# A change to a kernel

A Trainium2 kernel in Tile for eight cores. Each change is traced through the code before it is run; then its result is given, and at the end why.

## The inputs

From the reference program:

~~~python
D_MODEL = 1024
BATCH = 1
SEQ = 512
DEPTH = 2
HEAD_DIM = 64
N_HEADS_A = D_MODEL // (2 * HEAD_DIM)
N_HEADS_B = D_MODEL // (2 * HEAD_DIM)
N_KV_B = N_HEADS_B // 4
N_HEADS_C = D_MODEL // HEAD_DIM
WINDOW_B = 128
DILATION_PAIRS = ((128, 1), (512, 4), (2048, 16))
BLOCK = 128
D_FF = 4 * D_MODEL
EPS = 1e-6
EVEN_IN_WIDTH = 3 * N_HEADS_A * HEAD_DIM + N_HEADS_B * HEAD_DIM + 2 * N_KV_B * HEAD_DIM
EVEN_MIX_WIDTH = (N_HEADS_A + N_HEADS_B) * HEAD_DIM
ODD_IN_WIDTH = 3 * N_HEADS_C * HEAD_DIM + N_HEADS_C
ODD_MIX_WIDTH = N_HEADS_C * HEAD_DIM
kernel_name = "hybrid_dilated_swa_sink_fox_sqrelu"
_drawn_inputs = setup_float32
def setup_float32(seed: int = 0) -> dict:
    key = jax.random.key(0)
    ks = jax.random.split(key, 18)
    n_even = (DEPTH + 1) // 2
    n_odd = DEPTH // 2
    d = D_MODEL
    def nrm(k, shape, fan_in):
        return jax.random.normal(k, shape, jnp.float32) * fan_in ** -0.5
    def gain(k, shape):
        return 1.0 + 0.02 * jax.random.normal(k, shape, jnp.float32)
    return {
        "x": jax.random.normal(ks[0], (BATCH, SEQ, d), jnp.float32),
        "g_mix": gain(ks[1], (DEPTH, d)),
        "g_mlp": gain(ks[2], (DEPTH, d)),
        "w_in_even": nrm(ks[3], (n_even, d, EVEN_IN_WIDTH), d),
        "a_q_gain": gain(ks[4], (n_even, HEAD_DIM)),
        "a_k_gain": gain(ks[5], (n_even, HEAD_DIM)),
        "b_q_gain": gain(ks[6], (n_even, HEAD_DIM)),
        "b_k_gain": gain(ks[7], (n_even, HEAD_DIM)),
        "b_sinks": 0.5 * jax.random.normal(ks[8], (n_even, N_HEADS_B), jnp.float32),
        "w_out_even": nrm(ks[9], (n_even, EVEN_MIX_WIDTH, d), EVEN_MIX_WIDTH),
        "w_in_odd": nrm(ks[10], (n_odd, d, ODD_IN_WIDTH), d),
        "b_forget": jax.random.uniform(ks[11], (n_odd, N_HEADS_C), jnp.float32, 2.0, 6.0),
        "c_q_gain": gain(ks[12], (n_odd, HEAD_DIM)),
        "c_k_gain": gain(ks[13], (n_odd, HEAD_DIM)),
        "w_out_odd": nrm(ks[14], (n_odd, ODD_MIX_WIDTH, d), ODD_MIX_WIDTH),
        "w_up": nrm(ks[15], (DEPTH, d, D_FF), d),
        "w_down": nrm(ks[16], (DEPTH, D_FF, d), D_FF),
    }
def setup_float32(seed=0):
    import zlib
    import numpy as np
    out = dict(_drawn_inputs(seed))
    spreads = {}
    factors = {'g_mix': 4.632,
     'a_q_gain': 8.0,
     'a_k_gain': 8.0,
     'b_q_gain': 8.0,
     'b_k_gain': 8.0,
     'c_q_gain': 8.0,
     'c_k_gain': 8.0,
     'b_sinks': 64.0}
    for name, (base, spread) in spreads.items():
        noise = np.random.default_rng([zlib.crc32(name.encode()), seed]).standard_normal(out[name].shape)
        drawn = base * np.exp(spread * noise) if base else spread * noise
        out[name] = __import__('jax').numpy.asarray(drawn.astype(out[name].dtype))
    for name, factor in factors.items():
        out[name] = (out[name] * factor).astype(out[name].dtype)
    return out
def setup_inputs():
    return {k: jnp.asarray(v).astype(jnp.bfloat16) for k, v in setup_float32(0).items()}
~~~

## The kernel

This version passes the check below.

~~~python
import math
import numpy as np
import ml_dtypes
from concourse import bass, mybir
ALL = ("core_a", "core_b", "hbm")
F32 = mybir.dt.float32
BF = mybir.dt.bfloat16
FP = mybir.dt.float16
FR = mybir.dt.float32r
ALU = mybir.AluOpType
AF = mybir.ActivationFunctionType
EPS = 1e-6
NEG = -1.0e30
BIG = 3.0e38
def input_shard_spec():
    return {
        "g_mlp": (None, ALL),
        "w_out_even": (None, None, ALL),
        "w_out_odd": (None, None, ALL),
        "w_up": (None, None, ALL),
        "w_down": (None, ALL, None),
    }
def _tables():
    p = np.arange(128)[:, None]
    ta = np.full((8, 128, 512), NEG, np.float32)
    tb = np.full((8, 128, 256), NEG, np.float32)
    da = 384 + p - np.arange(512)[None, :]
    db = 128 + p - np.arange(256)[None, :]
    mult = np.zeros(da.shape)
    mult += (da >= 0) & (da <= 128)
    mult += (da >= 0) & (da % 4 == 0) & (da <= 512)
    mult += (da >= 0) & (da % 16 == 0) & (da <= 2048)
    ok = mult > 0
    okb = (db >= 0) & (db < 128)
    slopes = 2.0 ** (-8.0 * np.arange(1, 17) / 16)
    for c in range(8):
        ta[c][ok] = (np.log(np.maximum(mult, 1)) - slopes[8 + c] * da)[ok]
        tb[c][okb] = (-slopes[c] * db)[okb]
    return ta, tb
def _consts():
    c = np.zeros((128, 896), np.float32)
    c[:, 0:128] = np.eye(128)
    c[0:64, 128:192] = 1.0
    c[64:128, 192:256] = 1.0
    q, k = np.arange(128)[:, None], np.arange(128)[None, :]
    c[:, 256:384] = np.where(k > q, NEG, 0.0)
    c[:, 384:512] = np.where(q <= k, 1.0, 0.0)
    c[:, 512:896] = 1.0
    return c.astype(ml_dtypes.bfloat16)
def kernel(tc, ins, outs):
    nc = tc.nc
    out = outs[0]
    ta_np, tb_np = _tables()
    ta_d = nc.inline_tensor(ta_np, name="tab_a")
    tb_d = nc.inline_tensor(tb_np, name="tab_b")
    cst_d = nc.inline_tensor(_consts(), name="cst")
    G = [list(range(8))]
    with tc.sbuf_pool(name="sb", bufs=1) as sb, tc.psum_pool(name="ps", bufs=1) as ps:
        def T(shape, dt, name):
            return sb.tile(shape, dt, name=name)
        def W(shape, dt, tag, bufs):
            return sb.tile(shape, dt, name=tag, tag=tag, bufs=bufs)
        def mm():
            return ps.tile([128, 512], F32, name="mm", tag="mm", bufs=3)
        def sc():
            return ps.tile([128, 512], F32, name="sc", tag="sc", bufs=3)
        def tp(dt=BF):
            return ps.tile([128, 8, 128], dt, name="sc", tag="sc", bufs=3)
        def sm():
            return ps.tile([128, 512], F32, name="sm", tag="sm", bufs=2)
        x = ins["x"][0]
        xt = W([128, 4, 1024], BF, "big", 1)
        cst = T([128, 896], BF, "cst")
        rows = T([16, 128], BF, "rows")
        nc.sync.dma_start(out=rows[0:8, :], in_=ins["g_mix"][0].rearrange("(a b) -> a b", a=8))
        nc.scalar.dma_start(out=cst[:, 0:256], in_=cst_d[:, 0:256])
        for t in range(2):
            nc.scalar.dma_start(out=xt[:, t, :], in_=x[t * 128:(t + 1) * 128, :])
        nc.scalar.preload_act_table_set("natural_log_exp_and_others")
        pid = nc.sync.partition_id()
        ident = cst[:, 0:128]
        bdones = cst[:, 128:256]
        maskneg = cst[:, 256:384]
        trione = cst[:, 384:896]
        w0 = W([128, 8, 384], BF, "win", 1)
        we = ins["w_in_even"][0].rearrange("(kt p) n -> p kt n", p=128)
        kv = nc.s_assert_within(pid >> 2, 0, 1, skip_runtime_bounds_check_because="the core index is below 8")
        def load_w0(*sl):
            for lo, off in sl:
                nc.sync.dma_start(out=w0[:, :, lo:lo + 64], in_=we[:, :, bass.ds(off, 64)])
        load_w0((0, pid * 64), (64, pid * 64 + 1536), (128, pid * 64 + 512), (192, kv * 64 + 2048))
        for t in range(2, 4):
            nc.sync.dma_start(out=xt[:, t, :], in_=x[t * 128:(t + 1) * 128, :])
        load_w0((256, pid * 64 + 1024), (320, kv * 64 + 2176))
        rows2 = T([16, 128], BF, "rows2")
        nc.gpsimd.dma_start(out=rows2[0:2, :], in_=ins["g_mlp"][:, :])
        for r, (a, b) in enumerate((("a_q_gain", "b_q_gain"), ("a_k_gain", "b_k_gain"))):
            nc.gpsimd.dma_start(out=rows2[3 + r:4 + r, 0:64], in_=ins[a][:, :])
            nc.gpsimd.dma_start(out=rows2[3 + r:4 + r, 64:128], in_=ins[b][:, :])
        for r, a in enumerate(("c_q_gain", "c_k_gain")):
            nc.gpsimd.dma_start(out=rows2[5 + r:6 + r, :].rearrange("a (o n) -> a o n", o=2), in_=ins[a][:, :].rearrange("a (o n) -> a o n", o=1).to_broadcast([1, 2, 64]))
        TA = T([128, 512], F32, "TA")
        TB = T([128, 256], F32, "TB")
        sinkr = T([128, 1], BF, "sinkr")
        nc.sync.dma_start(out=rows2[2:3, :], in_=ins["g_mix"][1:2, bass.ds(pid * 128, 128)])
        nc.sync.dma_start(out=sinkr[:], in_=ins["b_sinks"][:, bass.ds(pid, 1)].partition_broadcast(128).rearrange("p a b -> p (a b)"))
        nc.sync.dma_start(out=TA[:], in_=ta_d[bass.ds(pid, 1)].rearrange("a p k -> (a p) k"))
        nc.sync.dma_start(out=TB[:], in_=tb_d[bass.ds(pid, 1)].rearrange("a p k -> (a p) k"))
        xc = T([128, 4, 128], BF, "xc")
        nc.sync.dma_start(out=xc[:], in_=x[:, bass.ds(pid * 128, 128)].rearrange("(t p) d -> p t d", p=128))
        wo0 = T([128, 8, 128], BF, "wo0")
        woe = ins["w_out_even"][0]
        for i in range(2):
            nc.sync.dma_start(out=wo0[i * 64:(i + 1) * 64], in_=woe[i * 512:(i + 1) * 512, :].rearrange("(r p) n -> p r n", p=64))
        wu, wd = [], []
        def load_mlp(l):
            u = T([128, 8, 512], BF, "wu0") if l == 0 else W([128, 8, 512], BF, "big", 1)
            d = T([128, 4, 1024], BF, "wd0") if l == 0 else W([128, 4, 1024], BF, "big2", 1)
            wu.append(u)
            wd.append(d)
            us_, ds_ = ins["w_up"][l].rearrange("(kt p) n -> p kt n", p=128), ins["w_down"][l].rearrange("(kt p) n -> p kt n", p=128)
            nu, nd = (8, 1) if l == 0 else (2, 1)
            return [(u[:, i:i + nu, :], us_[:, i:i + nu, :]) for i in range(0, 8, nu)] + \
                [(d[:, i:i + nd, :], ds_[:, i:i + nd, :]) for i in range(0, 4, nd)]
        later = []
        def feed(ap):
            if later:
                dst, src = later.pop(0)
                nc.gpsimd.tensor_copy(dst[:, 0, 0:1], ap)
                nc.sync.dma_start(out=dst, in_=src)
        first = load_mlp(0)
        nc.sync.dma_start(out=first[0][0], in_=first[0][1])
        nc.sync.dma_start(out=cst[:, 256:896], in_=cst_d[:, 256:896])
        epsb = T([128, 1], F32, "epsb")
        nc.vector.memset(epsb[:], EPS)
        eps2b = T([128, 1], F32, "eps2b")
        nc.vector.memset(eps2b[:], EPS * EPS)
        eps8 = T([8, 128], BF, "eps8")
        nc.vector.memset(eps8[:], EPS * 64.0 / 1024.0)
        wz = T([128, 256], BF, "wz")
        nc.vector.memset(wz[:], 0.0)
        onesc = T([128, 1], BF, "onesc")
        nc.vector.memset(onesc[:], 1.0)
        ones8 = T([8, 128], F32, "ones8")
        nc.vector.memset(ones8[:], 1.0)
        NH, HT = 2, 256
        yall = [[T([128, 8, HT], FP, f"yall{l}{h}") for h in range(NH)] for l in range(2)]
        x1all = [[T([128, 8, HT], BF, f"x1all{l}{h}") for h in range(NH)] for l in range(2)]
        prt = [[T([128, 8, HT], BF, f"prt{l}{h}") for h in range(NH - l)] for l in range(2)]
        ss1 = [[T([8, HT], F32, f"ss1_{l}{h}") for h in range(NH)] for l in range(2)]
        x2all = [T([128, 8, HT], FP, f"x2all{h}") for h in range(NH)]
        ss2 = [T([8, HT], F32, f"ss2_{h}") for h in range(NH)]
        oall = T([128, 2, 8, 128], BF, "oall")
        prc = [T([128, 8, 128], BF, f"prc{c}") for c in range(2)]
        oac = [T([128, 8, 128], BF, f"oac{c}") for c in range(2)]
        shared = [t[:] for t in (*yall[0], *yall[1], *x1all[0], *x1all[1], *prt[0], *prt[1],
                                 *ss1[0], *ss1[1], *x2all, *ss2, oall, *prc, *oac)]
        with tc.collective(replica_groups=G, shared_outs=shared, sems=len(shared)) as cc:
            sems = iter(cc.sems)
            def bcast(dst, src, **kw):
                s = next(sems)
                inc = cc.remote_dma_broadcast_einops(dst[:], src[:], remote_sem=s, **kw)
                cc.wait_inc(s, inc, acquire=[dst[:]])
            wh = T([128, 8, 384], FP, "wh")
            wl = T([128, 8, 256], FP, "wl")
            gc = T([128, 16], F32, "gc")
            gsm = T([128, 3, 8], F32, "gsm")
            gt = T([128, 2, 8], F32, "gt")
            gq = T([128, 2], F32, "gq")
            nsink = T([128, 1], F32, "nsink")
            bdr = T([128, 128], FR, "bdr")
            ident16 = T([128, 128], FP, "ident16")
            xres = [T([128, HT], F32, f"xres{h}") for h in range(NH)]
            xg = [T([128, HT], F32, f"xg{h}") for h in range(NH)]
            def gains_first():
                gp = tp()
                nc.tensor.transpose(gp[:, 0, 0:8], rows[0:8, :], ident[0:8, 0:8])
                nc.vector.tensor_copy(gsm[:, 2, :], gp[:, 0, 0:8])
                nc.vector.tensor_scalar(gt[:, 0, :], gsm[:, 2, :], 2097153.0, None, ALU.mult)
                nc.vector.tensor_tensor(gt[:, 1, :], gt[:, 0, :], gsm[:, 2, :], ALU.subtract)
                nc.vector.tensor_tensor(gsm[:, 0, :], gt[:, 0, :], gt[:, 1, :], ALU.subtract)
                nc.vector.tensor_tensor(gsm[:, 1, :], gsm[:, 2, :], gsm[:, 0, :], ALU.subtract)
            def fold():
                for m in range(2):
                    for kt in range(8):
                        cs = slice(m * 128, m * 128 + 128)
                        nc.vector.tensor_scalar(wh[:, kt, cs], w0[:, kt, cs], gsm[:, 0, kt:kt + 1], None, ALU.mult)
                        if kt == 7:
                            nc.vector.tensor_scalar(wl[:, kt, cs], w0[:, kt, cs], gsm[:, 1, kt:kt + 1], None, ALU.mult)
                        elif kt >= 5:
                            nc.gpsimd.tensor_scalar(wl[:, kt, cs], w0[:, kt, cs], gsm[:, 1, kt:kt + 1], None, ALU.mult)
                        else:
                            nc.scalar.activation(wl[:, kt, cs], w0[:, kt, cs], AF.Copy, scale=gsm[:, 1, kt:kt + 1])
                for kt in range(8):
                    last = nc.vector.tensor_scalar(wh[:, kt, 256:384], w0[:, kt, 256:384], gsm[:, 2, kt:kt + 1], None, ALU.mult)
                return last
            def gains_rest():
                gp = tp()
                nc.tensor.transpose(gp[:, 0, 0:7], rows2[0:7, :], ident[0:7, 0:7])
                nc.vector.tensor_copy(gc[:, 8:15], gp[:, 0, 0:7])
                nc.vector.tensor_scalar(gq[:], gc[:, 11:15:2], 0.125, None, ALU.mult)
                nc.vector.tensor_scalar(nsink[:], sinkr[:], -1.0, None, ALU.mult)
            def residual(h):
                r = tp()
                for i in range(2):
                    nc.tensor.transpose(r[:, i, :], xc[:, 2 * h + i, :], ident)
                nc.vector.tensor_copy(xres[h][:], r[:, 0:2, :])
                nc.scalar.activation(xg[h][:], xres[h][:], AF.Copy, scale=gc[:, 8:9])
            qT = [T([128, 512], (F32, FP)[l], f"qT{l}") for l in range(2)]
            kT = [T([128, 512], (F32, FP)[l], f"kT{l}") for l in range(2)]
            V = [T([128, 4, 128], FP, f"V{l}") for l in range(2)]
            rst0 = [T([128, 2], F32, f"rst{h}") for h in range(NH)]
            e0 = [T([128, 2], BF, f"e0{h}") for h in range(NH)]
            ncum = T([128, 2, 512], F32, "ncum")
            lhi = T([128, 4, 2], BF, "lhi")
            llo = T([128, 4, 2], BF, "llo")
            xT0w = W([128, 4, 1024], BF, "big2", 1)
            xT0 = [xT0w[:, 2 * h:2 * h + 2, :].rearrange("p a (k t) -> p (a k) t", t=HT) for h in range(NH)]
            marks = {}
            def prep_t(h):
                for g in range(2):
                    p = tp()
                    for i in range(2):
                        for k in range(4):
                            nc.tensor.transpose(p[:, 2 * k + i, :], xt[:, 2 * h + i, (4 * g + k) * 128:(4 * g + k + 1) * 128], ident)
                        yield
                    dst = xT0[h][:, 4 * g:4 * g + 4, :]
                    src = p[:].rearrange("p (k i) t -> p k (i t)", k=4)
                    if g == 0 or h == 1:
                        nc.vector.tensor_copy(dst, src)
                    else:
                        nc.scalar.copy(dst, src)
            def prep_s(h):
                ssx = T([128, 2], F32, f"ssx{h}")
                for i in range(2):
                    t = 2 * h + i
                    junk = W([128, 8, HT], BF, "snd", 2)[:, 0:4, :].rearrange("p a b -> p (a b)")
                    if i == 1:
                        nc.scalar.activation(junk, xt[:, t, :], AF.Square, accum_out=ssx[:, i:i + 1])
                    else:
                        nc.vector.tensor_tensor_reduce(junk, xt[:, t, :], xt[:, t, :], 1.0, 0.0, ALU.mult, ALU.add, ssx[:, i:i + 1])
                nc.vector.tensor_scalar(e0[h][:], ssx[:], EPS / 16.0, 64.0 * EPS * EPS, ALU.mult, ALU.add)
                nc.scalar.activation(rst0[h][:], ssx[:], AF.Ln, bias=epsb[:], scale=1.0 / 1024)
                nc.scalar.activation(rst0[h][:], rst0[h][:], AF.Exp, scale=-0.5)
            def qkv(l, h, xT, w):
                nv = 128 if l == 0 else 130
                qk = [mm(), mm()]
                vv = mm()
                sq = W([128, 512], FR, "sq", 2)
                rs = W([128, 512], F32, "rs", 2)
                hs = slice(2 * h, 2 * h + 2)
                v3 = vv[:, 0:2 * nv].rearrange("p (i n) -> p i n", i=2)
                if l == 1:
                    sb8 = T([8, HT], BF, f"sb8{h}")
                    rv = T([128, 2], F32, f"rv{h}")
                    nc.gpsimd.tensor_copy(sb8[:], ss2[h][:])
                def proj(m):
                    n = 0
                    for pi, wp in enumerate(w):
                        for kt in range(8):
                            nc.tensor.matmul(qk[m][:, 0:HT], wp[:, kt, m * 128:(m + 1) * 128], xT[:, kt, :],
                                             start=kt == 0 and pi == 0, stop=kt == 7 and pi == len(w) - 1)
                            n += 1
                            if n % 4 == 0:
                                yield
                    nc.scalar.activation(sq[:, m * HT:(m + 1) * HT], qk[m][:, 0:HT], AF.Square)
                def vals():
                    for i in range(2):
                        for kt in range(8):
                            nc.tensor.matmul(vv[:, i * nv:(i + 1) * nv], xT[:, kt, i * 128:(i + 1) * 128], w[0][:, kt, 256:256 + nv], start=kt == 0, stop=kt == 7)
                        yield
                    if l == 0:
                        for i in range(2):
                            nc.vector.tensor_scalar(V[0][:, 2 * h + i, :], v3[:, i, :], rst0[h][:, i:i + 1], None, ALU.mult)
                def norm(m):
                    ms = sm()
                    cs = slice(m * HT, (m + 1) * HT)
                    nc.tensor.matmul(ms[:, 0:HT], bdr[:], sq[:, cs], start=True, stop=False)
                    if l == 0:
                        for i in range(2):
                            nc.tensor.matmul(ms[:, i * 128:(i + 1) * 128], e0[h][:, i:i + 1].to_broadcast([128, 128]), ident, start=False, stop=i == 1)
                    else:
                        nc.tensor.matmul(ms[:, 0:HT], eps8[:], sb8[:], start=False, stop=True)
                    nc.scalar.activation(rs[:, cs], ms[:, 0:HT], AF.Ln, bias=eps2b[:] if l == 1 else 0.0, scale=1.0 / 64)
                    marks[l, h, m] = nc.scalar.activation(rs[:, cs], rs[:, cs], AF.Exp, scale=-0.5)
                    if m == 0:
                        nc.vector.scalar_tensor_tensor(qT[l][:, h * HT:(h + 1) * HT], qk[0][:, 0:HT], gq[:, l:l + 1], rs[:, 0:HT], ALU.mult, ALU.mult)
                    else:
                        nc.vector.scalar_tensor_tensor(kT[l][:, h * HT:(h + 1) * HT], qk[1][:, 0:HT], gc[:, 12 + 2 * l:13 + 2 * l], rs[:, HT:512], ALU.mult, ALU.mult)
                def gate_rs():
                    rp = sm()
                    for i in range(2):
                        nc.tensor.matmul(rp[:, i:i + 1], ss2[h][:, i * 128:(i + 1) * 128], ones8[:, 0:1], start=True, stop=True)
                    nc.scalar.activation(rv[:], rp[:, 0:2], AF.Ln, bias=epsb[:], scale=1.0 / 1024)
                    nc.scalar.activation(rv[:], rv[:], AF.Exp, scale=-0.5)
                def gate_vals():
                    z = T([128, 2, 2], F32, f"z{h}")
                    for i in range(2):
                        nc.vector.scalar_tensor_tensor(z[:, i, :], v3[:, i, 128:130], rv[:, i:i + 1], bfr[:], ALU.mult, ALU.add)
                    az = T([128, 2, 2], F32, f"az{h}")
                    nc.vector.scalar_tensor_tensor(az[:], z[:], -1.0, z[:], ALU.mult, ALU.min)
                    nc.scalar.activation(az[:], az[:], AF.Exp)
                    nc.scalar.activation(az[:], az[:], AF.Ln, bias=1.0)
                    lf = T([128, 2, 2], F32, f"lf{h}")
                    nc.vector.scalar_tensor_tensor(lhi[:, hs, :], z[:], 0.0, az[:], ALU.min, ALU.subtract)
                    nc.vector.scalar_tensor_tensor(lf[:], z[:], 0.0, az[:], ALU.min, ALU.subtract)
                    nc.vector.tensor_tensor(llo[:, hs, :], lf[:], lhi[:, hs, :], ALU.subtract)
                    for i in range(2):
                        nc.vector.tensor_scalar(V[1][:, 2 * h + i, :], v3[:, i, 0:128], rv[:, i:i + 1], None, ALU.mult)
                def cumsum():
                    for hd in range(2):
                        cp = mm()
                        lo = h * HT
                        for j in range(2):
                            src = trione[:, 0:HT - j * 128]
                            for part in (lhi, llo):
                                nc.tensor.matmul(cp[:, j * 128:HT], part[:, 2 * h + j, hd:hd + 1].to_broadcast([128, 128]), src,
                                                 start=j == 0 and part is lhi, stop=j == 1 and part is llo)
                        if h == 0:
                            nc.scalar.mul(ncum[:, hd, 0:HT], cp[:, 0:HT], -1.0)
                        else:
                            nc.vector.tensor_scalar(ncum[:, hd, lo:lo + HT], cp[:, 0:HT], -1.0, ncum[:, hd, lo - 1:lo], ALU.mult, ALU.add)
                        yield
                if l == 0:
                    yield from proj(0)
                    yield from proj(1)
                    norm(0)
                    vg = vals()
                    next(vg)
                    yield
                    norm(1)
                    yield from vg
                else:
                    yield from proj(0)
                    pk = proj(1)
                    next(pk)
                    norm(0)
                    yield
                    yield from pk
                    gate_rs()
                    vg = vals()
                    next(vg)
                    yield
                    norm(1)
                    yield from vg
                    gate_vals()
                    yield
                    yield from cumsum()
            ybf = [[T([128, HT], FP, f"ybf{l}{h}") for h in range(NH)] for l in range(2)]
            def softmax(l, t, hd, n, s, bias, sink):
                nm = f"{l}{t}{hd}"
                S = W([128, 520], F32, "S", 3)
                neg = T([128, 1], F32, "neg" + nm)
                P = W([128, 520], FP, "P", 4)
                den = T([128, 1], F32, "den" + nm)
                if sink:
                    nc.gpsimd.tensor_copy(S[:, n:n + 1], nsink[:])
                nc.vector.tensor_tensor_reduce(S[:, 0:n], s[:, 0:n], bias, -1.0, nsink[:] if sink else BIG, ALU.add, ALU.min, neg[:])
                ne = n + (1 if sink else 0)
                nc.scalar.activation(P[:, 0:ne], S[:, 0:ne], AF.Exp, bias=neg[:], scale=-1.0, accum_out=den[:])
                nc.vector.reciprocal(den[:], den[:])
                nc.vector.tensor_scalar(P[:, 0:n], P[:, 0:n], den[:], None, ALU.mult)
                return P
            def attn(l, h):
                yp = sm()
                blocks, todo = [], []
                for i in range(2):
                    t = 2 * h + i
                    ts = slice(t * 128, (t + 1) * 128)
                    for hd in range(2):
                        j0 = max(t - 1, 0) if (l == 0 and hd == 1) else 0
                        n = (t + 1 - j0) * 128
                        ph = slice(hd * 64, hd * 64 + 64)
                        s = sc()
                        nc.tensor.matmul(s[:, 0:n], qT[l][ph, ts], kT[l][ph, j0 * 128:(t + 1) * 128], start=True, stop=l == 0)
                        if l == 1:
                            nc.tensor.matmul(s[:, n - 128:n], ident, maskneg, start=False, stop=True)
                            bias = ncum[:, hd, 0:n]
                        elif hd == 0:
                            bias = TA[:, (3 - t) * 128:512]
                        else:
                            bias = TB[:, 256 - n:256]
                        todo.append((i, hd, j0, n // 128, (l, t, hd, n, s, bias, l == 0 and hd == 1)))
                        def soft():
                            i_, hd_, j_, n_, args = todo.pop(0)
                            blocks.append((i_, hd_, j_, n_, softmax(*args)))
                        if l == 0 or len(blocks) + len(todo) == 4:
                            while todo:
                                soft()
                        yield
                        if l == 1 and len(todo) == 3:
                            soft()
                prev = None
                def pv():
                    i, hd, j0, nb, PT = prev
                    ph = slice(hd * 64, hd * 64 + 64)
                    for b in range(nb):
                        nc.tensor.matmul(yp[ph, i * 128:(i + 1) * 128], V[l][:, j0 + b, ph], PT[:, b, :], start=b == 0, stop=b == nb - 1)
                for bi, (i, hd, j0, nb, P) in enumerate(blocks):
                    PT = W([128, 4, 128], FP, "PT", 4)
                    p = tp(FP)
                    for b in range(nb):
                        nc.tensor.transpose(p[:, b, :], P[:, b * 128:(b + 1) * 128], ident16[:])
                    if bi % 2 == 0:
                        nc.vector.tensor_copy(PT[:, 0:nb, :], p[:, 0:nb, :])
                    else:
                        nc.scalar.copy(PT[:, 0:nb, :], p[:, 0:nb, :])
                    yield
                    if prev is not None:
                        pv()
                    prev = (i, hd, j0, nb, PT)
                yield
                pv()
                nc.vector.tensor_copy(ybf[l][h][:], yp[:, 0:HT])
                bcast(yall[l][h], ybf[l][h], repeat="R p f -> S p R f")
                yield
            x1 = [[T([128, HT], F32, f"x1_{l}{h}") for h in range(NH)] for l in range(2)]
            r2 = [[T([128, HT], F32, f"r2_{l}{h}") for h in range(NH)] for l in range(2)]
            def stats(src, dst, ny=2):
                s2 = W([128, HT], BF, "s2", 2)
                nc.scalar.activation(s2[:], src[:], AF.Square)
                for _ in range(ny):
                    yield
                sp = sm()
                nc.tensor.matmul(sp[0:1, 0:HT], onesc[:], s2[:], start=True, stop=True)
                sr = W([1, HT], F32, "sr", 2)
                nc.scalar.copy(sr[:], sp[0:1, 0:HT])
                bcast(dst, sr, repeat="R p f -> S (R p) f")
                yield
            def outproj(l, h):
                op = sc()
                for r in range(8):
                    nc.tensor.matmul(op[:, 0:HT], wo[l][:, r, :], yall[l][h][:, r, :], start=r == 0, stop=r == 7)
                pay = T([128, HT], BF, f"pay{l}{h}")
                nc.vector.scalar_tensor_tensor(pay[:], op[:, 0:HT], gc[:, 8 + l:9 + l], xg[h][:], ALU.mult, ALU.add)
                bcast(x1all[l][h], pay, repeat="R p f -> S p R f")
                nc.vector.tensor_tensor(x1[l][h][:], op[:, 0:HT], xres[h][:], ALU.add)
                yield from stats(x1[l][h], ss1[l][h], 4)
            def rstd2(l, h):
                sp = sm()
                nc.tensor.matmul(sp[:, 0:HT], ones8[:], ss1[l][h][:], start=True, stop=True)
                nc.scalar.activation(r2[l][h][:], sp[:, 0:HT], AF.Ln, bias=epsb[:], scale=1.0 / 1024)
                nc.scalar.activation(r2[l][h][:], r2[l][h][:], AF.Exp, scale=-1.0)
            def mlp_up(l, h, us):
                for mp in range(2):
                    u = mm()
                    for m in range(2):
                        for kt in range(8):
                            mi = 2 * mp + m
                            nc.tensor.matmul(u[:, m * HT:(m + 1) * HT], wu[l][:, kt, mi * 128:(mi + 1) * 128], x1all[l][h][:, kt, :], start=kt == 0, stop=kt == 7)
                            if kt % 4 == 3:
                                yield
                    ur = W([128, 512], FP, "ur", 2)
                    nc.scalar.activation(ur[:], u[:], AF.Relu)
                    nc.vector.tensor_tensor(us[:, 2 * mp:2 * mp + 2, :].rearrange("p a b -> p (a b)"), ur[:], ur[:], ALU.mult)
                    feed(ur[:, 0:1])
            def mlp(l, h):
                us = W([128, 4, HT], BF, "us", 2)
                yield from mlp_up(l, h, us)
                snd = W([128, 8, HT], BF, "snd", 2)
                for mp in range(4):
                    if mp == 2:
                        rstd2(l, h)
                    d = mm()
                    for m in range(2):
                        mi = 2 * mp + m
                        for kt in range(4):
                            nc.tensor.matmul(d[:, m * HT:(m + 1) * HT], wd[l][:, kt, mi * 128:(mi + 1) * 128], us[:, kt, :], start=kt == 0, stop=kt == 3)
                        yield
                    dst = snd[:, 2 * mp:2 * mp + 2, :].rearrange("p a b -> p (a b)")
                    if mp % 2 == 0:
                        nc.vector.tensor_copy(dst, d[:])
                    else:
                        nc.scalar.copy(dst, d[:])
                    if mp < 3:
                        feed(dst[:, 0:1])
                bcast(prt[l][h], snd, rearrange="R p S f -> S p R f")
            def mlp_last():
                us = W([128, 4, HT], BF, "us", 2)
                yield from mlp_up(1, 1, us)
                for c in range(2):
                    if c == 1:
                        rstd2(1, 1)
                    snd = W([128, 8, HT], BF, "snd", 2)
                    for q in range(2):
                        d = mm()
                        for m in range(4):
                            mi = 4 * q + m
                            for kt in range(4):
                                nc.tensor.matmul(d[:, m * 128:(m + 1) * 128], wd[1][:, kt, mi * 128:(mi + 1) * 128], us[:, kt, c * 128:(c + 1) * 128], start=kt == 0, stop=kt == 3)
                            if m % 2:
                                yield
                        dst = snd[:, 2 * q:2 * q + 2, :].rearrange("p a b -> p (a b)")
                        nc.vector.tensor_copy(dst[:, 0:256], d[:, 0:256])
                        nc.scalar.copy(dst[:, 256:512], d[:, 256:512])
                    bcast(prc[c], snd[:, 0:4, :].rearrange("p a (b f) -> p (a b) f", f=128), rearrange="R p S f -> S p R f")
            def fin_last(c):
                sp = sm()
                for r in range(8):
                    nc.tensor.matmul(sp[:, 0:128], ident, prc[c][:, r, :], start=r == 0, stop=r == 7)
                cs = slice(c * 128, (c + 1) * 128)
                tmp = W([128, HT], F32, "tmp", 2)
                nc.vector.tensor_tensor(tmp[:, 0:128], sp[:, 0:128], r2[1][1][:, cs], ALU.mult)
                ob = T([128, 128], BF, f"obc{c}")
                nc.vector.tensor_tensor(ob[:], tmp[:, 0:128], x1[1][1][:, cs], ALU.add)
                yield
                p = tp()
                nc.tensor.transpose(p[:, 0, :], ob[:], ident)
                ot = T([128, 128], BF, f"otc{c}")
                nc.vector.tensor_copy(ot[:], p[:, 0, :])
                bcast(oac[c], ot, repeat="R p f -> S p R f")
                nc.sync.dma_start(out=out[0, HT + c * 128:HT + (c + 1) * 128, :], in_=oac[c][:].rearrange("p r f -> p (r f)"))
                yield
            def fin(l, h):
                if l == 0:
                    x1g = W([128, HT], F32, "x1g", 1)
                    nc.scalar.activation(x1g[:], x1[0][h][:], AF.Copy, scale=gc[:, 10:11])
                    r2g = W([128, HT], F32, "r2g", 1)
                    nc.scalar.activation(r2g[:], r2[0][h][:], AF.Copy, scale=gc[:, 10:11])
                sp = sm()
                for r in range(8):
                    nc.tensor.matmul(sp[:, 0:HT], ident, prt[l][h][:, r, :], start=r == 0, stop=r == 7)
                tmp = W([128, HT], F32, "tmp", 2)
                if l == 0:
                    nc.vector.tensor_tensor(tmp[:], sp[:, 0:HT], r2g[:], ALU.mult)
                    pay = T([128, HT], FP, f"pay2{h}")
                    nc.vector.tensor_tensor(pay[:], tmp[:], x1g[:], ALU.add)
                    bcast(x2all[h], pay, repeat="R p f -> S p R f")
                    tmp2 = W([128, HT], F32, "tmp", 2)
                    nc.vector.tensor_tensor(tmp2[:], sp[:, 0:HT], r2[0][h][:], ALU.mult)
                    nc.vector.tensor_tensor(xres[h][:], tmp2[:], x1[0][h][:], ALU.add)
                    nc.scalar.activation(xg[h][:], xres[h][:], AF.Copy, scale=gc[:, 9:10])
                    yield from stats(xres[h], ss2[h], 4)
                    return
                nc.vector.tensor_tensor(tmp[:], sp[:, 0:HT], r2[l][h][:], ALU.mult)
                ob = T([128, HT], BF, f"ob{h}")
                nc.vector.tensor_tensor(ob[:], tmp[:], x1[1][h][:], ALU.add)
                yield
                yield
                p = tp()
                for i in range(2):
                    nc.tensor.transpose(p[:, i, :], ob[:, i * 128:(i + 1) * 128], ident)
                ot = T([128, 2, 128], BF, f"ot{h}")
                nc.vector.tensor_copy(ot[:], p[:, 0:2, :])
                bcast(oall, ot, repeat="R p t f -> S p t R f")
                nc.sync.dma_start(out=out[0, h * HT:(h + 1) * HT, :].rearrange("(t p) d -> p t d", p=128),
                                  in_=oall[:].rearrange("p t r f -> p t (r f)"))
            w1 = W([128, 8, 386], BF, "win", 1)
            wodd = ins["w_in_odd"][0].rearrange("(kt p) n -> p kt n", p=128)
            bfr = T([128, 2], BF, "bfr")
            wo1 = T([128, 8, 128], BF, "wo1")
            wo = [wo0, wo1]
            def run(g, n=10 ** 6):
                for _ in range(n):
                    if next(g, True):
                        return
            def weave(main, bg, n=1):
                for _ in main:
                    run(bg, n)
            def chain(*gs):
                for g in gs:
                    yield from g
            def each(f, *a):
                f(*a)
                yield
            def warm(n, pool=sm):
                p = pool()
                for _ in range(n):
                    nc.tensor.matmul(p[:, 0:256], wz[:, 0:128], wz[:], start=True, stop=True)
            with tc.manual_schedule(engines={mybir.EngineType.PE}):
                warm(8)
                gains_first()
                prep_s(0)
                warm(4)
                run(prep_t(0))
                nc.vector.tensor_copy(bdr[:], bdones)
                nc.vector.tensor_copy(ident16[:], ident)
                fold()
                for s in range(3):
                    nc.sync.dma_start(out=w1[:, :, s * 128:(s + 1) * 128], in_=wodd[:, :, bass.ds(pid * 128 + s * 1024, 128)])
                nc.sync.dma_start(out=w1[:, :, 384:386], in_=wodd[:, :, bass.ds(pid * 2 + 3072, 2)])
                last = nc.sync.dma_start(out=bfr[:], in_=ins["b_forget"][:, bass.ds(pid * 2, 2)].partition_broadcast(128).rearrange("p a b -> p (a b)"))
                g = qkv(0, 0, xT0[0], [wh, wl])
                run(g, 4)
                run(prep_t(1))
                run(g, 4)
                gains_rest()
                run(g)
                with tc.issue_after(marks[0, 0, 1].ins):
                    prep_s(1)
                residual(0)
                bg = qkv(0, 1, xT0[1], [wh, wl])
                run(bg, 2)
                a0 = attn(0, 0)
                run(a0, 3)
                run(bg, 1)
                run(a0, 1)
                run(bg, 1)
                run(a0, 1)
                run(bg, 1)
                run(a0, 2)
                run(bg, 1)
                run(a0, 1)
                run(bg, 1)
                run(a0)
                for dst, src in first[1:]:
                    nc.gpsimd.tensor_copy(dst[:, 0, 0:1], ybf[0][0][:, 0:1])
                    nc.sync.dma_start(out=dst, in_=src)
                run(bg)
                woo = ins["w_out_odd"][0].rearrange("(kt p) n -> p kt n", p=128)
                later.extend([(wo1[:, i:i + 4, :], woo[:, i:i + 4, :]) for i in (0, 4)] + load_mlp(1))
                a1 = attn(0, 1)
                run(a1, 2)
                o0 = outproj(0, 0)
                run(o0, 1)
                run(a1, 2)
                run(a1, 2)
                m0 = mlp(0, 0)
                run(a1, 2)
                run(m0, 1)
                run(a1)
                run(m0, 1)
                run(o0)
                residual(1)
                run(m0, 6)
                weave(outproj(0, 1), m0)
                run(m0)
                m1 = mlp(0, 1)
                run(m1, 8)
                weave(fin(0, 0), m1)
                run(m1)
                g = qkv(1, 0, x2all[0], [w1])
                run(g, 7)
                f = fin(0, 1)
                run(f, 1)
                a0 = attn(1, 0)
                run(a0, 3)
                run(g)
                run(a0, 1)
                run(f)
                warm(2, mm)
                for _ in range(4):
                    run(a0, 1)
                    warm(2, mm)
                run(a0)
                bg = qkv(1, 1, x2all[1], [w1])
                run(bg, 5)
                o0 = outproj(1, 0)
                run(bg, 2)
                run(o0, 1)
                a1 = attn(1, 1)
                warm(2, sc)
                run(a1, 3)
                run(bg)
                run(a1, 1)
                m0 = mlp(1, 0)
                run(m0, 2)
                run(a1, 2)
                run(m0, 1)
                run(a1, 2)
                run(m0, 1)
                run(a1)
                run(o0)
                run(m0, 4)
                weave(outproj(1, 1), m0)
                run(m0)
                m1 = mlp_last()
                run(m1, 8)
                weave(fin(1, 0), m1)
                run(m1, 3)
                weave(chain(each(run, m1, 2), fin_last(0)), m1)
                run(m1)
                warm(12)
                run(fin_last(1))
~~~

## The check

Each version is built for the chip and then run in the instruction-level simulator with its race detector on. The run must end, and the outputs must be finite and agree with the reference within bounds. A version can fail by a data race, a semaphore race, a deadlock, NaN or inf, wrong values, a read of memory that it has not written, or a refusal by the build. The simulator fills memory that was never written with NaN and refuses most reads of bytes that still belong to an earlier tile. Tile gives a tile its slot at its first write; tiles of one tag take their slots in the order in which the code first writes them, while other ready work may be reordered; a deadlock over slots is found when the kernel is built.

## Change 1, to the kernel above

~~~diff
--- before.py
+++ after.py
@@ -253,7 +253,6 @@
                 if l == 1:
                     sb8 = T([8, HT], BF, f"sb8{h}")
                     rv = T([128, 2], F32, f"rv{h}")
-                    nc.gpsimd.tensor_copy(sb8[:], ss2[h][:])
                 def proj(m):
                     n = 0
                     for pi, wp in enumerate(w):
@@ -334,6 +333,8 @@
                     yield from proj(0)
                     pk = proj(1)
                     next(pk)
+                    yield
+                    nc.gpsimd.tensor_copy(sb8[:], ss2[h][:])
                     norm(0)
                     yield
                     yield from pk
@@ -427,6 +428,8 @@
                 nc.scalar.copy(sr[:], sp[0:1, 0:HT])
                 bcast(dst, sr, repeat="R p f -> S (R p) f")
                 yield
+            def regain(h):
+                nc.scalar.activation(xg[h][:], xres[h][:], AF.Copy, scale=gc[:, 9:10])
             def outproj(l, h):
                 op = sc()
                 for r in range(8):
@@ -526,11 +529,12 @@
                     pay = T([128, HT], FP, f"pay2{h}")
                     nc.vector.tensor_tensor(pay[:], tmp[:], x1g[:], ALU.add)
                     bcast(x2all[h], pay, repeat="R p f -> S p R f")
+                    if h == 1:
+                        yield
                     tmp2 = W([128, HT], F32, "tmp", 2)
                     nc.vector.tensor_tensor(tmp2[:], sp[:, 0:HT], r2[0][h][:], ALU.mult)
                     nc.vector.tensor_tensor(xres[h][:], tmp2[:], x1[0][h][:], ALU.add)
-                    nc.scalar.activation(xg[h][:], xres[h][:], AF.Copy, scale=gc[:, 9:10])
-                    yield from stats(xres[h], ss2[h], 4)
+                    yield from stats(xres[h], ss2[h], 4 - 3 * h)
                     return
                 nc.vector.tensor_tensor(tmp[:], sp[:, 0:HT], r2[l][h][:], ALU.mult)
                 ob = T([128, HT], BF, f"ob{h}")
@@ -630,24 +634,31 @@
                 weave(fin(0, 0), m1)
                 run(m1)
                 g = qkv(1, 0, x2all[0], [w1])
-                run(g, 7)
+                run(g, 8)
+                regain(0)
                 f = fin(0, 1)
                 run(f, 1)
                 a0 = attn(1, 0)
                 run(a0, 3)
                 run(g)
                 run(a0, 1)
+                run(f, 1)
+                warm(3, mm)
+                bg = qkv(1, 1, x2all[1], [w1])
+                run(a0, 1)
+                run(bg, 1)
+                run(a0, 1)
+                run(bg, 1)
                 run(f)
-                warm(2, mm)
-                for _ in range(4):
-                    run(a0, 1)
-                    warm(2, mm)
+                run(a0, 1)
+                run(bg, 1)
+                run(a0, 1)
                 run(a0)
-                bg = qkv(1, 1, x2all[1], [w1])
-                run(bg, 5)
+                run(bg, 3)
                 o0 = outproj(1, 0)
                 run(bg, 2)
                 run(o0, 1)
+                regain(1)
                 a1 = attn(1, 1)
                 warm(2, sc)
                 run(a1, 3)
~~~

### Trace

1. The diff, hunk by hunk.
 - `qkv`: the Pool copy `sb8[:] <- ss2[h][:]` leaves the generator's head.
 - `qkv`, l=1 branch: a `yield` is added after `next(pk)`, and the copy now sits just before `norm(0)`.
 - `regain(h)`: new; a ScalarE op writes `xg[h]` from `xres[h]` and `gc[:, 9:10]`.
 - `fin`, l=0: for h=1 a `yield` falls between the `bcast` and `tmp2`, so `sp` (tag sm, 2 banks) is held over it. The `xg` write goes, and `stats` gets `4 - 3 * h` delays.
 - Schedule: `run(g, 8)`, `regain(0)`, `f` and `bg` interleaved with `a0`, one `warm(3, mm)` in place of five `warm(2, mm)`, `run(bg, 3)`, `regain(1)`.

2. Yields of `qkv(1, h)`, with `w = [w1]`.
 - `proj(0)` gives y1 (kt 0-3) and y2 (kt 4-7).
 - Square of m=0 and kt 0-3 of m=1 then run up to y3, the new one.
 - The `sb8` copy and `norm(0)` lead to y4; kt 4-7 of m=1 to y5.
 - Square, `gate_rs` and value block 0 lead to y6; `norm(1)` and value block 1 to y7; `gate_vals` to y8; `cumsum` to y9 and y10.
 - Formerly `gate_vals` ended at the seventh yield, and `run(g, 7)` stopped there. `run(g, 8)` stops at the same place. The old `run(bg, 5)` ended after value block 0, which is now y6.

3. Is `sb8` written before its first reader, and is `ss2[h]` filled by then? The reader is `nc.tensor.matmul(ms[:, 0:HT], eps8[:], sb8[:], ...)` in `norm(0)`, traced straight after the copy; `norm(1)` comes later. For h=0, `weave(fin(0, 0), m1)` runs the generator to its end, so `bcast(dst, sr, ...)` into `ss2[0]` has been traced before `g` exists. For h=1 the order has changed, so `bg` has to be walked in full.

4. The walk after `regain(0)`:
 - `run(f, 1)`: x1g, r2g, eight matmuls into `sp`, `tmp`, `pay`, bcast of `x2all[1]`, stop.
 - `run(a0, 3)`: three score blocks. `run(g)`: two cumsums, g ends.
 - `run(a0, 1)`: softmax 0, score block 3, softmaxes 1-3.
 - `run(f, 1)`: `tmp2`, `xres[1]`, Square into s2, stop at the single delay yield.
 - `warm(3, mm)`; a0 transposes block 0; bg y1; a0 transposes block 1; bg y2.
 - `run(f)`: the sum matmul, `sr`, bcast of `ss2[1]`, f ends.
 - a0: pv(0) and transposes of block 2; bg y3; a0: pv(1) and transposes of block 3; `run(a0)`: pv(2), pv(3), `ybf`, bcast.
 - `run(bg, 3)`: y4 to y6.
 The copy for h=1 belongs to y4, and the bcast of `ss2[1]` with its `cc.wait_inc(s, inc, acquire=[dst[:]])` is traced three stops earlier. `gate_rs`, the other reader of `ss2[1]`, belongs to y6. No reader precedes the acquire.

5. Does bg read `x2all[1]` too early? bg's first matmul is in y1. The bcast into `x2all[1]` with its acquire was traced in the first `run(f, 1)`. That order holds, and its payload `pay` needs only `sp`, `r2g` and `x1g`, all earlier.

6. Can the held `sp` starve tag sm? PE order is fixed, so a PE write waiting for a bank whose release lies behind a later PE instruction would be a cycle. `sp` is released by `tmp2`'s VectorE read, traced in the second `run(f, 1)`. Between the two stops PE runs score blocks (tag sc) and `cumsum` (tag mm): no sm tile. The next sm writes are the `stats` row, then `yp` at pv(0), then `ms` at bg y4. `tmp2` needs `sp`, `r2[0][1]` and a `tmp` slot; with two tmp slots, the older one's readers are finished earlier ops. No PE instruction after the `stats` matmul stands in that chain.

7. `yp` holds one sm bank from pv(0) to the `ybf` copy. During that span PE runs only a0's transposes and pv, and bg y3, which uses mm. Even with the `stats` bank still unread by `nc.scalar.copy(sr[:], ...)`, two banks suffice. The `ms` of y4 takes the bank freed by that copy or by the `ybf` copy, both behind PE work already issued.

8. Tag mm, 3 banks, in write order: g's cp0 and cp1, the warm tile, bg's qk0, qk1, vv.
 - The cp tiles are freed by the ScalarE negations; the warm tile has no reader and is freed by its own matmuls.
 - qk0 needs a bank of cp0, cp1 or warm, never one of its own successors. qk1 is written in y3 and vv in y6, each taking a bank of cp0, cp1 or warm.
 - bg's cumsum tiles follow in `run(bg)`: qk0 ends with the `qT` write of `norm(0)`, qk1 with `norm(1)`, both traced before.
 No cycle arises. `m0`'s `u` tiles still come after `run(bg)`.

9. Tag sc: score block 3 wants the bank of block 0, which softmax 0 frees by reading `ncum[:, 0, 0:128]`. `run(g)` lies between `run(a0, 3)` and `run(a0, 1)`, so the cumsum matmuls stand ahead on PE. The transposes then take banks freed by the VectorE reductions of blocks 1 to 3. bg takes no sc tile, and `outproj(1, 0)` follows the end of a0.

10. SBUF slots. sq and rs have two buffers: g's tiles are dead after its `norm(1)`, so bg's find a slot. s2 and sr have two each, with the same sequence of uses as before. PT has four: a0's four blocks. `sb8`, `rv` and `xres` keep their names and sizes; no new tile is added.

11. Does bg's early work overwrite what a0 reads? `norm` for h=1 writes `qT[1][:, 256:512]` and `kT[1][:, 256:512]`; a0 with h=0 reads columns below 256. V rows 2 and 3 and `lhi` slice 2:4 are likewise apart. These closures rest on disjoint columns, and `norm` comes after a0 anyway.

12. `regain`: `xg[0]` is next read in `outproj(1, 0)`, run after `regain(0)`; `xg[1]` in `outproj(1, 1)`, after `regain(1)`. `xres[0]` was written by `fin(0, 0)`, `xres[1]` by the second `run(f, 1)`. `gc[:, 9]` comes from `nc.vector.tensor_copy(gc[:, 8:15], ...)` in `gains_rest`. Could `xg` still hold the layer-0 value at a reader? No: each `regain` is traced between the last layer-0 read and the layer-1 read. ScalarE may take a per-partition pointer scale from SBUF, and the op is the removed one moved.

13. Semaphores: each `bcast` takes `next(sems)`, one per shared buffer. The set of calls is unchanged, and `x2all[1]`, `ss2[1]`, `yall[1][0]` keep their order on all eight cores. Across cores, each wait has its own core's send ahead of it: the `ss2[1]` send needs `xres[1]`, which needs no later arrival. The waiting Pool copy of `sb8` stands after the a0 bcast in code.

14. One thing remains: `warm(3, mm)` reads `wz`, set at the start, and its output is unread. By the Trainium skill's PSUM page, a group that begins with the clearing matmul does not add onto what an earlier group left in the bank, and `start=kt == 0` of bg's qk0 does that.

15. Weighing: the riskiest new access is the Pool read of `ss2[1]` into `sb8`, now behind a generator that starts before `ss2[1]` is sent; `run(f)` before bg's third stop closes it. The second is `sp` held over a yield, closed by the second `run(f, 1)` with no sm write between. No fault was found; the forecast is a pass, with residual doubt over the scheduler's slot search.

Verdict before the run: it passes the check (chance of passing: 90 in 100).

### Result

The version passed the check.

## Why change 1 passed

A near version read memory that it had not written, or went out of bounds:

~~~text
concourse.bass_interp.WorkerFailure: Worker process crashed during simulation: 1 (exit code 1), 2 (exit code 1), 3 (exit code 1), 4 (exit code 1), 5 (exit code 1), 6 (exit code 1), 7 (exit code 1), 8 (exit code 1)
Worker 1 raised RuntimeError: Attempt to read data for sbuf tensor ss2_1_173 (id: 42) accessed memory that's uninitialized
(The other workers' errors are in this exception's `raised`, and on stderr.)
~~~

From that version to this one:

~~~diff
--- before.py
+++ after.py
@@ -254,5 +254,4 @@
                     sb8 = T([8, HT], BF, f"sb8{h}")
                     rv = T([128, 2], F32, f"rv{h}")
-                    nc.gpsimd.tensor_copy(sb8[:], ss2[h][:])
                 def proj(m):
                     n = 0
@@ -336,4 +335,5 @@
                     next(pk)
                     yield
+                    nc.gpsimd.tensor_copy(sb8[:], ss2[h][:])
                     norm(0)
                     yield
~~~

The easiest place to break is `sb8`, because `bg` is now started before `ss2[1]` is sent. The order in the schedule is: first `run(bg, 1)`, second `run(bg, 1)`, `run(f)`, third `run(bg, 1)`, `run(bg, 3)`. `run(f)` traces `bcast(dst, sr, repeat="R p f -> S (R p) f")` for `ss2[1]`, and its `cc.wait_inc(s, inc, acquire=[dst[:]])` makes, of this core's reads and writes of that buffer, only the later-traced ones wait for the count. In this version `nc.gpsimd.tensor_copy(sb8[:], ss2[h][:])` stands just before `norm(0)`, so it is traced in the first trip of `run(bg, 3)`, after `run(f)`. `gate_rs`, the other reader, is traced later still.

The near version differs only in that line. At the head of the generator's body it is traced at the first `run(bg, 1)`, before the send and its acquire, so nothing holds it back. The message, "sbuf tensor ss2_1_173 ... accessed memory that's uninitialized", names `ss2[1]` and no instruction. The reader is this Pool copy: `gate_rs`, the only other reader, is traced after the acquire in both versions, and moving the copy alone removes the fault. The deciding rule comes from the code and from how `wait_inc` acts: it executes nothing itself in this kernel, and of the reads and writes of the acquired buffer only those traced after it wait. The kernel before the change kept the copy at the head safely, because `run(f)` preceded `bg = qkv(1, 1, ...)`.

On a chip. No chip run of this version is shown, and a pass in the simulator leaves that open.

The trace in hindsight. The forecast was right. Step 4, with the yield count of step 2, decided it: the copy falls in the fourth trip of `bg`, after `run(f)`. Two details are wrong. Step 4's "traced three stops earlier": four calls lie between `run(f)` and `run(bg, 3)`, namely `run(a0, 1)`, `run(bg, 1)`, `run(a0, 1)`, `run(a0)`. Step 9's "banks freed by the VectorE reductions of blocks 1 to 3": four transpose tiles share three banks, so the fourth takes the first transpose tile's bank, freed by its `PT` copy. Neither alters the outcome. The pass settles step 15's doubt about the slot search for this build.

To carry over. When a generator is started earlier in a hand-written schedule, check at which trip each read of a remotely filled buffer is traced, and that the broadcast with its acquire has been traced before it; code at the generator's head runs at its first trip.
